# A change to a kernel

A Trainium2 kernel in raw Bass. Each change is traced through the code before it is run; then its result is given, and at the end why.

## The inputs

From the reference program:

~~~python
D_MODEL = 1024
BATCH = 1
SEQ = 256
DEPTH = 1
DEC_BATCH = 8
DEC_SEQ = 8
PAST_LEN = 2048
PAGE_SIZE = 128
GLA_HEADS = 4
GLA_DK = D_MODEL // 8
GLA_DV = D_MODEL // 4
GLA_KEY = GLA_HEADS * GLA_DK
GLA_VAL = GLA_HEADS * GLA_DV
GATE_RANK = 16
GATE_NORMALIZER = 16.0
GLA_CHUNK = 64
RMS_EPS = 1e-6
POOL_GROUPS = 4
POOL_WIDTH = D_MODEL // 2
POOL_GC = POOL_WIDTH // POOL_GROUPS
POOL_WINDOWS = (2, 4, 8, 16)
POOL_WMAX = 16
POOL_BUF = POOL_WMAX - 1
N_EXPERTS = 32
TOP_K = 4
D_FF = D_MODEL
SWIGLU_LIMIT = 7.0
GLU_ALPHA = 1.702
MOE_BLOCK = 128
LN_EPS = 1e-5
DEEPNORM_ALPHA = (2.0 * DEPTH) ** 0.25
DEEPNORM_BETA = (8.0 * DEPTH) ** -0.25
IN_SIZES = (GLA_KEY, GLA_KEY, GLA_VAL, GATE_RANK, GLA_VAL, POOL_WIDTH, D_MODEL, D_MODEL)
N_IN = sum(IN_SIZES)
kernel_name = 'gla_pool_gated_moe_deepnorm_step'
~~~

The reference program's inputs, by name, type and shape:

~~~text
x_prompt: float32 [1, 256, 1024]
x_sample: float32 [8, 8, 1024]
state_gla: float32 [1, 8, 4, 128, 256]
state_pool: float32 [1, 8, 15, 512]
w_in: float32 [1, 1024, 5648]
w_gk2: float32 [1, 16, 512]
b_gk: float32 [1, 512]
gla_norm_w: float32 [1, 256]
w_branch_gla: float32 [1, 1024, 1024]
w_pool_grp: float32 [1, 4, 128, 128]
pool_scale: float32 [1, 512]
w_branch_pool: float32 [1, 512, 1024]
b_gates: float32 [1, 2048]
w_out: float32 [1, 1024, 1024]
ln1_g: float32 [1, 1024]
ln1_b: float32 [1, 1024]
w_router: float32 [1, 1024, 32]
b_router: float32 [1, 32]
w_gu: float32 [1, 32, 1024, 2048]
b_gu: float32 [1, 32, 2048]
w_down: float32 [1, 32, 1024, 1024]
b_down: float32 [1, 32, 1024]
ln2_g: float32 [1, 1024]
ln2_b: float32 [1, 1024]
~~~

## The kernel

This version passes the check below. Parts that the changes do not touch are left out, as marked.

~~~python
from contextlib import ExitStack
import concourse.bass as bass
from concourse import mybir
D = 1024
KC = D // 128
NP, B, L = 256, 8, 8
NS = B * L
NT = NP + NS
HEADS, DK, DV = 4, 128, 256
C = 64
PBUF = 15
NE, TOPK = 32, 4
CAP = 64
PASSES = NT // CAP
RANKS = 24
# ... lines 16 to 18 left out
TILES = [(0, 128), (128, 128), (256, 64)]
# ... lines 20 to 23 left out
MORE = 4
MORE_AT = 12
SLOTS = MORE_AT + MORE
# ... lines 27 to 35 left out
UP_UNITS, DOWN_UNITS = KC, KC // 2
EXP_UNITS = UP_UNITS + DOWN_UNITS
# ... lines 38 to 61 left out
UNIT_SEQ = {unit_at(n): n for n in range(NE * EXP_UNITS)}
PERIOD = 4
# ... lines 64 to 117 left out
BR = DEC + 48
MISC = BR + 32
ARENA = MISC + 64
# ... lines 121 to 135 stand in the diff
LG = 13024
MX = 13120
RT = 13152
# ... lines 139 to 147 stand in the diff
    f32 = mybir.dt.float32
    i32 = mybir.dt.int32
    u32 = mybir.dt.uint32
    ALU = mybir.AluOpType
    ACT = mybir.ActivationFunctionType
    ds = bass.ds
    with ExitStack() as ctx:
        def sem(name):
            return ctx.enter_context(nc.semaphore(name))
        f32r = mybir.dt.float32r
        with nc.sbuf_tensor("arena_r", [128, ARENA], f32r) as ar_r, \
                nc.sbuf_tensor("ring_r", [128, MORE_AT, UNIT], f32r) as ring_r:
            pass
        ar = ctx.enter_context(nc.sbuf_tensor("arena", [128, ARENA], f32))
        ring = ctx.enter_context(nc.sbuf_tensor("ring", [128, MORE_AT, UNIT], f32))
        top_idx = ctx.enter_context(nc.sbuf_tensor("top_idx", [128, 8], u32))
        later = ctx.enter_context(nc.sbuf_tensor("later", [1, 2, RANKS], i32))
        n_later = ctx.enter_context(nc.sbuf_tensor("n_later", [1, 8], i32))
        ps = [ctx.enter_context(nc.psum_tensor(f"bank{i}", [128, 512], f32)) for i in range(8)]
        def reg(at, n, *dims, p=128, p0=0):
            v = ar[p0:p0 + p, at:at + n]
            if len(dims) == 1:
                v = v.rearrange("p (a b) -> p a b", a=dims[0])
            if len(dims) == 2:
                v = v.rearrange("p (a b c) -> p a b c", a=dims[0], b=dims[1])
            return v
        def cst(name, p=128, n=None):
            at, full = CST[name]
            return ar[0:p, CONST + at:CONST + at + (n or full)]
        ident = cst("ident")
        def reg_r(at, n, dim):
            return ar_r[:, at:at + n].rearrange("p (a b) -> p a b", a=dim)
# ... lines 180 to 210 left out
        wgrp = reg(SP + 512, 512, 4)
        wrt = reg(WRT, 256, KC)
        pool_out_p = ar[0:PBUF, SP + 1024:SP + 1536]
# ... lines 214 to 219 stand in the diff
        rows = ar[0:26, KE + 960:KE + 1088]
        bgu_rows = ar[0:NE, G:G + 2048]
        bdn_rows = ar[0:NE, BDR:BDR + D]
        gwt = ar[0:NE, GWT:GWT + NT]
        bgu = reg(BGU, 512, 16)
        cols = reg(COLS, 26)
        dec = reg(DEC, 48, HEADS)
# ... lines 227 to 243 stand in the diff
        lg = reg(LG, 3 * NE, 3)
        mx = reg(MX, 8)
        oh = reg(RT, 3 * TOPK * NE, 3, TOPK)
# ... lines 247 to 259 left out
        filled = [sem(f"slot{i}_filled") for i in range(SLOTS)]
# ... lines 261 to 325 left out
        y_centred = sem("y_centred")
        y_scaled = sem("y_scaled")
        dve_step = sem("dve_step")
# ... lines 329 to 335 stand in the diff
        slot_ready = sem("slot_ready")
        up_used = sem("up_used")
        down_used = sem("down_used")
        hg_ready = sem("hg_ready")
        hu_ready = sem("hu_ready")
        turned = sem("turned")
# ... lines 342 to 347 stand in the diff
        blk = sem("blk_step")
        def full(name):
            n = NO[name]
# ... lines 351 to 392 left out
        def slot_view(pos):
# ... lines 394 to 396 left out
            return reg(MORE_SLOTS + (s - MORE_AT) * UNIT, UNIT)
        def landed(n, m=None):
            s = POSITIONS[n % SLOTS]
            value = 16 * (MIX_FILLS[s] + n // SLOTS + 1)
            return filled[s], value if m is None else m * (16 * PERIOD * EXP_UNITS // SLOTS) + value
# ... lines 402 to 407 stand in the diff
            return view[:, :, NP:NT].rearrange("p h (c i) -> p h c i", i=L)
        ex = [ps[(i + 2) % 8] for i in range(8)]
        block = ctx.enter_context(nc.Block())
        @block.sync
        def _(sp):
            for t, (t0, n) in enumerate(TILES):
                src = x_p[0, t0:t0 + n, :] if t < 2 else x_s.rearrange("b s d -> (b s) d")
                sp.dma_start(xr[0:n, t, :], src).then_inc(x_in, 16)
            sp.dma_start(ident, c_cols[:, 0:128]).then_inc(ident_in, 16)
            for n, (kind, i) in enumerate(MIX_UNITS):
                if n == 1:
# ... lines 419 to 423 left out
                    for vec, count in ((b_gates, 16), (b_gk, 4), (gla_norm_w, 2), (pool_scale, 4)):
                        sp.dma_start(rows[at:at + count, :], vec[0, :].rearrange("(c p) -> c p", p=128)).then_inc(small_in, 16)
# ... lines 426 to 442 left out
            def load_unit(is_up, e, j, pos):
                s = POSITIONS[pos]
                dst = slot_view(pos)
                if is_up:
                    src = w_gu[0, ds(e, 1), j * 128:(j + 1) * 128, :].rearrange("e p n -> p (e n)")
                    sp.dma_start(dst, src).then_inc(filled[s], 16)
                else:
                    src = w_down[0, ds(e, 1), j * 256:(j + 1) * 256, :].rearrange("e (c p) n -> p (e c) n", p=128)
                    sp.dma_start(dst.rearrange("p (c n) -> p c n", c=2), src).then_inc(filled[s], 16)
            def next_unit(n, m=None):
                was_up, e, j = unit_at(n - SLOTS)
                count = e * (UP_UNITS if was_up else DOWN_UNITS) + j + 1
                if m is not None:
                    count = m * (PERIOD * (UP_UNITS if was_up else DOWN_UNITS)) + count
                sp.wait_ge(up_used if was_up else down_used, count)
# ... lines 458 to 468 left out
            first = UNIT_SEQ[(True, 3, 0)]
            for n in range(SLOTS, first):
                next_unit(n)
            with sp.Fori(0, (NE - 3) // PERIOD) as loop:
                m = sp.snap(loop)
                for n in range(first, first + PERIOD * EXP_UNITS):
                    next_unit(n, m)
            for n in range(first + (NE - 3) // PERIOD * PERIOD * EXP_UNITS, NE * EXP_UNITS):
                next_unit(n)
            sp.wait_ge(lists_ready, 1)
            count = sp.value_load(n_later[0:1, 0:1], min_val=0, max_val=RANKS)
            with sp.If(count > 0):
                with sp.Fori(0, count) as b:
# ... lines 482 to 488 stand in the diff
                else:
                    sp.wait_ge(ys_final, 2)
# ... lines 491 to 496 left out
        def _(pool):
# ... lines 498 to 500 left out
            pool.dma_start(brt, b_router[0:1, :].broadcast_to([128, NE])).then_inc(starts_in, 16)
# ... lines 502 to 526 left out
            for t, (t0, n) in enumerate(TILES):
# ... lines 528 to 530 left out
            pool.dma_start(ln1[0], ln1_g[0:1, :].broadcast_to([128, D])).then_inc(ln1_in, 16)
            pool.dma_start(ln1[1], ln1_b[0:1, :].broadcast_to([128, D])).then_inc(ln1_in, 16)
            pool.wait_ge(*full(("bb", 7)))
# ... lines 534 to 539 stand in the diff
            pool.wait_ge(ln2_in, 32)
            for t in range(2):
                pool.wait_ge(y_scaled, t + 1)
                for half in range(2):
                    part = y[:, t, half * 512:(half + 1) * 512]
                    nc.gpsimd.tensor_tensor(part, part, ln2[1][:, half * 512:(half + 1) * 512], ALU.add)\
                        .then_inc(y_final, 1)
        @block.tensor
        def _(pe):
            mm = nc.tensor.matmul
# ... lines 550 to 557 left out
            def weights_times(kind, i, rhs, chunks=KC, per_unit=2, between=None):
# ... lines 559 to 562 left out
                f0 = (i % per_unit) * 128
# ... lines 564 to 603 left out
            nc.tensor.transpose(o[:, 0:26], rows, ident[0:26, 0:26]).then_inc(full(("cols",))[0], 1)
# ... lines 605 to 659 left out
            for h in range(HEADS):
                outs = [claim(("o", h, vc)) for vc in range(2)]
                pe.wait_ge(ss_in[h], 16)
                def old_states(vc):
                    def one(b):
                        s0 = NP + b * L
# ... lines 666 to 672 left out
                for half in range(2):
                    o = claim(("kv", h, half))
                    for c2 in range(2):
                        p0 = half * C
# ... lines 677 to 683 left out
                for vc in range(2):
                    o = outs[vc]
                    f0 = h * DV + vc * 128
# ... lines 687 to 731 left out
            for g in range(4):
                pe.wait_ge(po_ready, g + 2)
                o = claim(("grp", g))
                mm(o[:, 0:NT], wgrp[:, g, :], po[:, g, :], start=True, stop=True).then_inc(full(("grp", g))[0], 1)
# ... lines 736 to 740 left out
            def turn_h(t, h_count):
                n = TILES[t][1]
                for half in range(2):
                    pe.wait_ge(h_ready, h_count + half)
                    o = claim(("ht", t, half))
                    for c in range(4):
                        f0 = (4 * half + c) * 128
# ... lines 748 to 756 left out
            def ranks(t, mask_count):
# ... lines 758 to 763 left out
                n = TILES[t][1]
                mm(o[:, 0:NE], cst("upto", p=n), msk[0:n, t, :], start=not before, stop=True)\
# ... lines 766 to 769 left out
            def first_gather(tiles, first):
                for c in range(KC):
# ... lines 772 to 778 stand in the diff
                pe.wait_ge(*unit_landed("out", j))
            samples_times("out", 0, ga, counted=merged)
# ... lines 781 to 799 left out
            ranks(1, 4)
            o = claim(("cnt",))
# ... lines 802 to 821 stand in the diff
                    for i in range(2):
                        for side in range(2):
                            last = mm(ex[i][side * CAP:(side + 1) * CAP, :], xgt[:, j, half * CAP:(half + 1) * CAP],
                                      w[:, i * D + side * 512:i * D + (side + 1) * 512],
                                      start=j == 0, stop=j == UP_UNITS - 1)
                    last.then_inc(up_used, 1)
            def turn_up(idx):
                pe.wait_ge(hg_ready, idx + 1)
                for c in range(4):
                    nc.tensor.transpose(ex[2][:, c * 128:(c + 1) * 128], hg[:, c * 128:(c + 1) * 128], ident)
                pe.wait_ge(hu_ready, idx + 1)
                for c in range(4):
                    last = nc.tensor.transpose(ex[3][:, c * 128:(c + 1) * 128], hu[:, c * 128:(c + 1) * 128], ident)
                last.then_inc(turned, 1)
            def expert_down(idx, where):
                pe.wait_ge(act_ready, idx + 1)
                for j in range(DOWN_UNITS):
                    pos, landing = where(j)
                    pe.wait_ge(*landing)
                    w = slot_view(pos).rearrange("p (c n) -> p c n", c=2)
                    for c in range(2):
                        for side in range(2):
                            last = mm(ex[4][side * CAP:(side + 1) * CAP, :], actt[:, 2 * j + c, :],
                                      w[:, c, side * 512:(side + 1) * 512], start=j == 0 and c == 0,
                                      stop=j == DOWN_UNITS - 1 and c == 1)
                    last.then_inc(down_used, 1)
            def units(is_up, e, m=None):
                def where(j):
# ... lines 850 to 888 stand in the diff
            released(1)
            pe.wait_ge(xgt_ready, 1)
            expert_up(units(True, 0), 0)
            pe.wait_ge(soft4_done, 1)
            o = claim(("gwt",))
            for t, (t0, n) in enumerate(TILES):
                last = nc.tensor.transpose(o[0:NE, t0:t0 + n], gw[0:n, t, :], ident[0:n, 0:n])
# ... lines 896 to 900 left out
            for t, (t0, n) in enumerate(TILES):
                for i in range(2):
# ... lines 903 to 928 stand in the diff
            steps = [0]
            def link(ins):
# ... lines 931 to 933 left out
            def high_part(n, half):
                act.wait_ge(filled[n % RING], 16 * (n // RING + 1))
                raw, hi, _ = parts(n)
                A(half_of(hi, half), half_of(raw, half), ACT.Copy).then_inc(high_ready, 1)
# ... lines 938 to 941 left out
            for c in range(KC):
                act.wait_ge(*full(("xt", c)))
                A(xt[0][:, c, :], bank(("xt", c))[:, 0:NT], ACT.Copy).then_inc(xt_high, 1)
# ... lines 945 to 948 left out
            A(wlr_parts[0].rearrange("p c (r n) -> p c r n", n=16), wlr.unsqueeze(2).broadcast_to([128, KC, 8, 16]),
              ACT.Copy).then_inc(wlr_high, 1)
            high_part(1, 0)
            high_part(1, 1)
            for i in range(4):
                act.wait_ge(*full(("k", i)))
                A(k[:, i, :], bank(("k", i))[:, 0:NT], ACT.Copy).then_inc(freed(("k", i)), 1)
                high_after(("k", i))
            act.wait_ge(*full(("lr",)))
            A(lrt, bank(("lr",))[0:16, 0:NT], ACT.Copy).then_inc(lr_ready, 1)
# ... lines 959 to 968 left out
            A(ee[:, :, :], ee[:, :, :], ACT.Ln, bias=1.0).then_inc(soft_ready, 1)
            act.wait_ge(xt_ready, KC)
# ... lines 971 to 978 left out
            A(qe[:, :, :], bb[:, :, :], ACT.Exp, scale=1.0 / 16).then_inc(exp_ready, 1)
            A(ke[:, :, :], bb[:, :, :], ACT.Exp, scale=-1.0 / 16).then_inc(exp_ready, 1)
            A(eb[:, :, :], ee[:, :, :], ACT.Exp, scale=1.0 / 16).then_inc(exp_ready, 1)
            A(bl[:, :, :], bl[:, :, :], ACT.Exp, scale=1.0 / 16).then_inc(exp_ready, 1)
            for j in range(1, 4):
                keep_v(j)
            for t, (t0, n) in enumerate(TILES):
                act.wait_ge(*full(("kt", t)))
                A(klt[0:n, t, :], bank(("kt", t))[0:n, :], ACT.Copy).then_inc(klt_ready, 1)
# ... lines 988 to 993 left out
            for h in range(HEADS):
                for i in (2 * h, 2 * h + 1):
                    act.wait_ge(*full(("g", i)))
                    A(gs[:, i, :], bank(("g", i))[:, 0:NT], ACT.Sigmoid).then_inc(sig_ready, 1)
# ... lines 998 to 1000 left out
                for vc in range(2):
                    act.wait_ge(*full(("o", h, vc)))
                    A(sq[:, vc, :], bank(("o", h, vc))[:, 0:NT], ACT.Square).then_inc(sq_ready, 1)
                    A(ot[:, 2 * h + vc, :], bank(("o", h, vc))[:, 0:NT], ACT.Copy).then_inc(freed(("o", h, vc)), 1)
# ... lines 1005 to 1017 left out
            for half in range(2):
                A(o_parts[0][:, 4 * half:4 * half + 4, :], ot[:, 4 * half:4 * half + 4, :], ACT.Copy).then_inc(o_high, 1)
# ... lines 1020 to 1031 left out
            for name, dst, n in ((("up",), pool_out_p, PBUF), (("us",), pool_out_s, NS)):
                act.wait_ge(*full(name))
                A(dst, bank(name)[0:n, :], ACT.Copy).then_inc(pool_out_ready, 1)
# ... lines 1035 to 1052 left out
            def turned_h(t):
                t0, n = TILES[t]
                for half in range(2):
                    act.wait_ge(*full(("ht", t, half)))
                    A(ot[:, 4 * half:4 * half + 4, t0:t0 + n],
                      bank(("ht", t, half))[:, 0:4 * n].rearrange("p (c n) -> p c n", n=n), ACT.Copy)\
                        .then_inc(ht_ready, 1)
            for i, t in enumerate(ORDER):
                n = TILES[t][1]
                act.wait_ge(var_ready, i + 1)
                A(rstd[0:n], mv[0:n, 1:2], ACT.Sqrt, bias=eps_ln[0:n]).then_inc(std_ready, 1)
                turned_h(t)
# ... lines 1065 to 1123 stand in the diff
                if t < 2:
                    act.wait_ge(y_centred, t + 1)
                    A(y[:, t, :], y[:, t, :], ACT.Copy, scale=rstd2[:, t:t + 1]).then_inc(y_scaled, 1)
        @block.vector
        def _(dve):
# ... lines 1129 to 1159 left out
            V.tensor_tensor(wlr_parts[1].rearrange("p c (r n) -> p c r n", n=16),
                            wlr.unsqueeze(2).broadcast_to([128, KC, 8, 16]),
                            wlr_parts[0].rearrange("p c (r n) -> p c r n", n=16), ALU.subtract).then_inc(wlr_ready, 1)
# ... lines 1163 to 1176 left out
            V.scalar_tensor_tensor(ee[:, :, :], bb[:, :, :], -1.0, bb[:, :, :], ALU.mult, ALU.max).then_inc(z_ready, 1)
# ... lines 1178 to 1183 left out
            for t, n in ((0, C), (1, L)):
                cum, dif, rest = by_chunk(ee, t), by_chunk(bb, t), by_chunk(bl, t)
# ... lines 1186 to 1194 left out
            V.tensor_tensor(qe[:, :, :], qe[:, :, :], q[:, :, :], ALU.mult).then_inc(qk_ready, 1)
            V.tensor_tensor(ke[:, :, :], ke[:, :, :], k[:, :, :], ALU.mult).then_inc(qk_ready, 1)
            low_after(("v", 1, 2))
            V.tensor_tensor(q[:, :, :], q[:, :, :], eb[:, :, :], ALU.mult).then_inc(qk_ready, 1)
            V.tensor_tensor(k[:, :, :], k[:, :, :], bl[:, :, :], ALU.mult).then_inc(qk_ready, 1)
# ... lines 1200 to 1220 left out
            for h in range(HEADS):
# ... lines 1222 to 1231 left out
                for c in range(4):
# ... lines 1233 to 1237 left out
                    else:
                        dve.wait_ge(sp_ready, 4 * h + c)
                        V.scalar_tensor_tensor(sp_st[:, h % 2, c, :], sp_st[:, h % 2, c - 1, :], dec[:, h, c:c + 1],
                                               src, ALU.mult, ALU.add).then_inc(sp_ready, 1)
# ... lines 1242 to 1267 left out
                V.tensor_tensor(ot[:, 2 * h:2 * h + 2, :], ot[:, 2 * h:2 * h + 2, :], gs[:, 2 * h:2 * h + 2, :],
                                ALU.mult).then_inc(ot_ready, 1)
            V.memset(up_pad[:, :, 0:PBUF], 0.0).then_inc(pads_zero, 1)
            for half in range(2):
                dve.wait_ge(o_high, half + 1)
                V.tensor_tensor(o_parts[1][:, 4 * half:4 * half + 4, :], ot[:, 4 * half:4 * half + 4, :],
                                o_parts[0][:, 4 * half:4 * half + 4, :], ALU.subtract).then_inc(o_split, 1)
# ... lines 1275 to 1296 left out
            for g in range(4):
# ... lines 1298 to 1312 left out
                V.scalar_tensor_tensor(po[:, g, NP:NT].rearrange("p (b s) -> p b s", s=L), cs[:, :, PBUF:], w,
                                       us_pad[:, g, :, PBUF:], ALU.mult, ALU.subtract).then_inc(po_ready, 1)
# ... lines 1315 to 1318 left out
            for g in range(4):
                dve.wait_ge(*full(("grp", g)))
                dve.wait_ge(pg_high, g + 1)
                V.scalar_tensor_tensor(pg[1][:, g, :], bank(("grp", g))[:, 0:NT], cols[:, 22 + g:23 + g], pg[0][:, g, :],
                                       ALU.mult, ALU.subtract).then_inc(pg_ready, 1)
# ... lines 1324 to 1329 left out
            for i in range(8):
# ... lines 1331 to 1334 left out
                V.tensor_tensor(ga[i], ga[i], gb[:, i, :], ALU.add).then_inc(merged, 1)
# ... lines 1336 to 1340 left out
            def scaled(dst, n, scale, bias, done):
                for half in range(2):
                    d = dst[:, half * 512:(half + 1) * 512]
                    V.scalar_tensor_tensor(d, d, scale, bias[0:n, half * 512:(half + 1) * 512],
                                           ALU.mult, ALU.add).then_inc(done, 1)
            def centred(src, dst, n, count, gain, scale):
                dve.wait_ge(ln_step, normed[0])
                V.bn_aggr(mv[0:n], st6[0:n, :, :]).then_inc(var_ready, 1)
                dve.wait_ge(var_ready, count)
                link(V.scalar_tensor_tensor(dst, src, mv[0:n, 0:1], gain[0:n], ALU.subtract, ALU.mult))
                dve.wait_ge(std_ready, count)
                return V.reciprocal(scale, scale)
            def route(i, t):
# ... lines 1354 to 1362 left out
                V.tensor_reduce(msk[0:n, t, :], oh[0:n, t, :, :].rearrange("p i e -> p e i"), mybir.AxisListType.X,
                                ALU.add).then_inc(mask_ready, 1)
# ... lines 1365 to 1368 left out
            def first_onehot(t):
                n = TILES[t][1]
                dve.wait_ge(*full(("rk", t)))
                V.tensor_tensor(rank[:, t, 0:NE], bank(("rk", t))[:, 0:NE], msk[:, t, :], ALU.mult)\
# ... lines 1373 to 1379 stand in the diff
            for s in range(2):
                dve.wait_ge(*full(("outs", s)))
                for side in range(2):
                    j = 2 * s + side
                    part = xr[0:NS, 2, j * 256:(j + 1) * 256]
                    last = V.scalar_tensor_tensor(part, part, ALPHA, bank(("outs", s))[side * NS:(side + 1) * NS, 0:256],
                                                  ALU.mult, ALU.add)
# ... lines 1387 to 1391 left out
            for t in range(2):
                for j in range(4):
                    dve.wait_ge(*full(("out", j, t)))
                    part = xr[:, t, j * 256:(j + 1) * 256]
# ... lines 1396 to 1409 left out
                        first_onehot(0).then_inc(onehot_early, 1)
                link(centred(xr[:, t, :], hrow[:, t, :], 128, t + 2, ln1[0], rstd))
                scaled(hrow[:, t, :], 128, rstd, ln1[1], h_ready)
# ... lines 1413 to 1427 stand in the diff
                V.tensor_copy(hu, ex[1][:, :]).then_inc(hu_ready, 1)
            def gated(idx, e, base, actt_read=None):
                dve.wait_ge(turned, idx + 1)
                for i, dst in ((0, g1), (1, u1)):
                    bias = bgu[:, 8 * i:8 * i + 8, ds(e, 1)].rearrange("p (h c) a -> p h c a", h=2)
                    V.tensor_tensor(dst.rearrange("p (h c) s -> p h c s", h=2),
                                    ex[2 + i][:, :].rearrange("p (c h s) -> p h c s", h=2, s=CAP),
                                    bias.broadcast_to([128, 2, 4, CAP]), ALU.add).then_inc(blk, 1)
                dve.wait_ge(blk, base + 1)
                V.tensor_scalar(g1[:, :, :], g1[:, :, :], LIMIT, None, ALU.min).then_inc(gate_ready, 1)
                dve.wait_ge(blk, base + 2)
                V.tensor_scalar(u1[:, :, :], u1[:, :, :], LIMIT, -LIMIT, ALU.min, ALU.max).then_inc(blk, 1)
                dve.wait_ge(blk, base + 3)
                dve.wait_ge(gate_ready, idx + 1)
                V.scalar_tensor_tensor(u1[:, :, :], u1[:, :, :], 1.0, g1[:, :, :], ALU.add, ALU.mult).then_inc(blk, 1)
                dve.wait_ge(blk, base + 4)
                dve.wait_ge(swish_ready, idx + 1)
                if actt_read is not None:
                    dve.wait_ge(down_used, actt_read)
                V.tensor_tensor(actt[:, :, :], u1[:, :, :], sg[:, :, :], ALU.mult).then_inc(act_ready, 1)
            def add_pieces(pair):
                for i in range(6):
                    t, half = i // 2, i % 2
# ... lines 1451 to 1473 stand in the diff
            dve.wait_ge(soft4_ready, 3)
            for t, (t0, n) in enumerate(TILES):
                last = V.reduce_sum(rsum[0:n, t:t + 1], sm[0:n, t, :], mybir.AxisListType.X)
            link(last)
            for t, (t0, n) in enumerate(TILES):
# ... lines 1479 to 1506 left out
            link(V.tensor_copy(later[0:1, 0, :], top24))
            V.tensor_scalar(later[0:1, 1, :], later[0:1, 0, :], NE - 1, None, ALU.bitwise_and).then_inc(lists_ready, 1)
            dve.wait_ge(lists_ready, 1)
            dve.sem_inc(freed(("cnt",)), 1)
            dve.wait_ge(*full(("gwt",)))
# ... lines 1512 to 1543 stand in the diff
            for t, (t0, n) in enumerate(TILES):
                for half in range(2):
# ... lines 1546 to 1573 left out
~~~

## The check

Each version is built for the chip and then run in the instruction-level simulator with its race detector on. The run must end, and the outputs must be finite and agree with the reference within bounds. A version can fail by a data race, a semaphore race, a deadlock, NaN or inf, wrong values, a read of memory that it has not written, or a refusal by the build. The simulator fills memory that was never written with NaN and refuses most reads of bytes that still belong to an earlier tile. The race detector takes semaphore waits and drains, with what follows from them, as order. Queue order serves between TensorE's matmuls and transposes, except in the row-tile case below; on another engine it does not order a compute instruction's write after an earlier compute instruction's read, whatever the distance. It also counts as data races, when nothing orders them, two engines on one PSUM bank and 32-partition quadrant, reads included; two matmuls from different row tiles of one tiling mode into one bank and quadrant; and two Pool instructions in which different Q7 cores both read or both write the same 16 partitions, the cores being counted from each operand's start partition. A wait on an engine's compute instruction covers its earlier compute instructions. Most reads of SBUF or PSUM bytes last written under another tensor's name are refused, padding included.

## Change 1, to the kernel above

~~~diff
--- before.py
+++ after.py
@@ -121,15 +121,12 @@
 H = 0
 Y = 3072
 XGT = 6144
-OHW = 7168
-ACTT = 7552
-G1 = 8064
 OH = 8704
-U1 = 9088
-SG = 9600
-HG = 10112
-HU = 10624
-RES = 11136
+SLOT_T = 9472
+ACTT = 10112
+G1 = 10624
+U1 = 11136
+SG = 11648
 RK = 12352
 GW = 12832
 MSK = 12928
@@ -139,9 +136,13 @@
 LISTS = 13536
 GWT = 14120
 BDR = 14440
-LN2 = BDR + D
-ST = LN2 + 2 * D
+HG = 15464
+HU = 15976
+RES = 16488
+WS = 17512
+RES_LOW = BDR
 MORE_SLOTS = 18432
+LN2 = MORE_SLOTS
 def build(nc, x_p, x_s, state_gla, state_pool, w_in, w_gk2, b_gk, gla_norm_w, w_bgla, w_grp, pool_scale,
           w_bpool, b_gates, w_out, ln1_g, ln1_b, w_router, b_router, w_gu, b_gu, w_down, b_down, ln2_g, ln2_b,
           c_cols, c_starts, c_lists, y_p, y_s, ngp, npp, ngs, nps):
@@ -214,6 +215,7 @@
         pool_out_s = ar[0:NS, SS:SS + 512]
         ln1 = (reg(KR, D), reg(BB, D))
         ln2 = (reg(LN2, D), reg(LN2 + D, D))
+        LN2_FREE = (NE - 1) * UP_UNITS + 1
         wlr = reg(KE, KC * 16, KC)
         wgk2 = ar[0:16, KE + 128:KE + 640]
         lrt = ar[0:16, KE + 640:KE + 960]
@@ -227,17 +229,17 @@
         brt = reg(BR, NE)
         hrow = reg(H, 3 * D, 3)
         y = reg(Y, 3 * D, 3)
-        xgt = reg(XGT, 1024, KC)
-        onehot = reg(OH, 3 * 128, 3)
-        onehot_w = reg(OHW, 3 * 128, 3)
+        xgt = reg(XGT, 2048, KC)
+        onehot = reg(OH, 768, 2, 3)
         actt = reg(ACTT, 512, KC)
         g1 = reg(G1, 512, KC)
         u1 = reg(U1, 512, KC)
         sg = reg(SG, 512, KC)
         hg = reg(HG, 512)
         hu = reg(HU, 512)
-        res = reg(RES, D)
-        slot_t = reg(ST, NT)
+        res_parts = (ar_r[:, RES:RES + D], ar_r[:, RES_LOW:RES_LOW + D])
+        slot_t = reg_r(SLOT_T, 2 * NT, 2)
+        slot_w = reg(WS, 2)
         rank = reg(RK, 3 * PASSES * NE, 3)
         gw = reg(GW, 3 * NE, 3)
         msk = reg(MSK, 3 * NE, 3)
@@ -329,7 +331,6 @@
         act_step = sem("act_step")
         onehot_early = sem("onehot_early")
         onehot_ready = sem("onehot_ready")
-        onehot_w_ready = sem("onehot_w_ready")
         gathered = sem("gathered")
         xgt_ready = sem("xgt_ready")
         slots_turned = sem("slots_turned")
@@ -342,6 +343,7 @@
         gate_ready = sem("gate_ready")
         swish_ready = sem("swish_ready")
         act_ready = sem("act_ready")
+        res_high = sem("res_high")
         res_ready = sem("res_ready")
         pieces = sem("pieces")
         added = sem("added")
@@ -402,6 +404,7 @@
         def landed_later(pos, b):
             s = POSITIONS[pos]
             return filled[s], b * 16 + 16 * (MIX_FILLS[s] + NE * EXP_UNITS // SLOTS + 1)
+        LATER_AT = SLOTS - EXP_UNITS
         def by_chunk(view, t):
             if t == 0:
                 return view[:, :, 0:NP].rearrange("p h (c i) -> p h c i", i=C)
@@ -482,7 +485,7 @@
                     e = sp.value_load(later[0:1, 1, ds(b, 1)], min_val=0, max_val=NE - 1)
                     sp.wait_ge(down_used, b * DOWN_UNITS + NE * DOWN_UNITS)
                     for j in range(EXP_UNITS):
-                        load_unit(j < UP_UNITS, e, j if j < UP_UNITS else j - UP_UNITS, j)
+                        load_unit(j < UP_UNITS, e, j if j < UP_UNITS else j - UP_UNITS, LATER_AT + j)
             for t, (t0, n) in enumerate(TILES):
                 if t < 2:
                     sp.wait_ge(y_final, 2 * t + 2)
@@ -534,6 +537,7 @@
             pool.dma_start(lists, c_lists).then_inc(late_in, 16)
             pool.wait_ge(*full(("lg", 1)))
             pool.dma_start(bdn_rows, b_down[0, :, :]).then_inc(bgu_in, 16)
+            pool.wait_ge(up_used, LN2_FREE)
             pool.dma_start(ln2[0], ln2_g[0:1, :].broadcast_to([128, D])).then_inc(ln2_in, 16)
             pool.dma_start(ln2[1], ln2_b[0:1, :].broadcast_to([128, D])).then_inc(ln2_in, 16)
             pool.wait_ge(stored, 16 * 2)
@@ -772,7 +776,7 @@
                     for t in tiles:
                         n = TILES[t][1]
                         last = mm(ex[6 + c // 4][:, (c % 4) * 128:(c % 4 + 1) * 128], hrow[0:n, t, c * 128:(c + 1) * 128],
-                                  onehot[0:n, t, :], start=first and t == tiles[0] and c % 4 == 0, stop=not first,
+                                  onehot[0:n, 0, t, :], start=first and t == tiles[0] and c % 4 == 0, stop=not first,
                                   skip_group_check=True)
                 return last
             for j in range(4):
@@ -802,20 +806,29 @@
             for t, (t0, n) in enumerate(TILES):
                 last = mm(o[0:1, 0:NE], cst("ones", p=n, n=1), msk[0:n, t, :], start=t == 0, stop=t == 2)
             last.then_inc(full(("cnt",))[0], 1)
-            def gather(pair_count):
-                pe.wait_ge(onehot_ready, pair_count)
+            def gather_pair(pair):
                 for c in range(KC):
                     for t, (t0, n) in enumerate(TILES):
                         last = mm(ex[6 + c // 4][:, (c % 4) * 128:(c % 4 + 1) * 128], hrow[0:n, t, c * 128:(c + 1) * 128],
-                                  onehot[0:n, t, :], start=t == 0, stop=t == 2)
+                                  onehot[0:n, pair, t, :], start=t == 0, stop=t == 2)
                 last.then_inc(gathered, 1)
-            def turn_slots(pair_count):
-                pe.wait_ge(onehot_w_ready, pair_count)
+            def gather_four(half):
+                for c in range(4):
+                    f0 = (4 * half + c) * 128
+                    for t, (t0, n) in enumerate(TILES):
+                        last = mm(ex[6 + c // 2][:, (c % 2) * 256:(c % 2 + 1) * 256], hrow[0:n, t, f0:f0 + 128],
+                                  onehot[0:n, :, t, :], start=t == 0, stop=t == 2)
+                last.then_inc(gathered, 1)
+            def turn_slots(pair):
                 for t, (t0, n) in enumerate(TILES):
-                    last = nc.tensor.transpose(ex[5][:, t0:t0 + n], onehot_w[0:n, t, :], ident[0:n, 0:n])
+                    nc.tensor.transpose(ex[5 + pair][:, t0:t0 + n], onehot[0:n, pair, t, :], ident[0:n, 0:n])
+                for t, (t0, n) in enumerate(TILES):
+                    last = mm(ex[5 + pair][:, NT:NT + NE], onehot[0:n, pair, t, :], gw[0:n, t, :], start=t == 0, stop=t == 2)
                 last.then_inc(slots_turned, 1)
-            def expert_up(where, half):
+            def expert_up(where, half, rest=None):
                 for j in range(UP_UNITS):
+                    if rest is not None and j == UP_UNITS // 2:
+                        pe.wait_ge(xgt_ready, rest)
                     pos, landing = where(j)
                     pe.wait_ge(*landing)
                     w = slot_view(pos)
@@ -850,39 +863,63 @@
                     n = UNIT_SEQ[(is_up, e, j)]
                     return n % SLOTS, landed(n, m)
                 return where
-            def scatter(pair, blocks):
+            def scatter(pair, of_quad, blocks, quads):
                 pe.wait_ge(res_ready, blocks)
-                pe.wait_ge(slot_ready, pair + 1)
+                pe.wait_ge(slot_ready, quads)
                 for i in range(6):
                     t, half = i // 2, i % 2
-                    t0, n = TILES[t]
+                    t0 = (0, 128, NT - 128)[t]
                     if i >= 3:
                         pe.wait_ge(added, pair * 6 + i - 2)
-                    mm(ex[5 + i % 3][0:n, :], slot_t[:, t0:t0 + n], res[:, half * 512:(half + 1) * 512],
-                       start=True, stop=True).then_inc(pieces, 1)
-            def pair_of_blocks(p, m=None, first=False, last=False):
-                pair = p if m is None else m * 2 + p
-                e = 2 * p if m is None else m * 4 + 2 * p
+                    for a in range(2):
+                        last = mm(ex[5 + i % 3][:, :], slot_t[:, of_quad, t0:t0 + 128],
+                                  res_parts[a][:, half * 512:(half + 1) * 512], start=a == 0, stop=a == 1)
+                    last.then_inc(pieces, 1)
+            def first_pair(q, m=None, first=False):
+                quad = q if m is None else m + q
+                e = 4 * q if m is None else m * 4 + 4 * q
                 turn_up(e)
                 if not first:
-                    scatter(pair - 1, e)
-                expert_up(units(True, 2 * p + 1, m), 1)
-                turn_slots(pair + 1)
+                    pe.wait_ge(added, quad * 12 - 6)
+                    scatter(quad * 2 - 1, 1, e, quad)
+                expert_up(units(True, 4 * q + 1, m), 1)
+                if first:
+                    pe.wait_ge(onehot_ready, 2)
+                else:
+                    pe.wait_ge(added, quad * 12)
+                turn_slots(0)
+                turn_slots(1)
+                expert_down(e, units(False, 4 * q, m))
+                if first:
+                    pe.wait_ge(slot_ready, 1)
+                    gather_pair(1)
+                turn_up(e + 1)
+                if first:
+                    pe.wait_ge(xgt_ready, 2)
+                expert_up(units(True, 4 * q + 2, m), 2)
+                pe.wait_ge(res_ready, e + 1)
+                expert_down(e + 1, units(False, 4 * q + 1, m))
+            def second_pair(q, m=None, last=False):
+                quad = q if m is None else m + q
+                e = 4 * q + 2 if m is None else m * 4 + 4 * q + 2
+                turn_up(e)
+                scatter(quad * 2, 0, e, quad + 1)
+                expert_up(units(True, 4 * q + 3, m), 3)
                 if last:
                     pe.wait_ge(act_ready, e + 1)
                     turn_up(e + 1)
+                    expert_down(e, units(False, 4 * q + 2, m))
                 else:
-                    if not first:
-                        pe.wait_ge(added, pair * 6)
-                    gather(pair + 2)
-                expert_down(e, units(False, 2 * p, m))
-                if not last:
+                    pe.wait_ge(onehot_ready, quad + 3)
+                    pe.wait_ge(added, quad * 12 + 6)
+                    gather_four(0)
+                    expert_down(e, units(False, 4 * q + 2, m))
+                    pe.wait_ge(xgt_ready, quad * 2 + 3)
+                    gather_four(1)
                     turn_up(e + 1)
-                if not last:
-                    pe.wait_ge(xgt_ready, pair + 2)
-                    expert_up(units(True, 2 * p + 2, m), 0)
+                    expert_up(units(True, 4 * q + 4, m), 0, rest=quad * 2 + 4)
                 pe.wait_ge(res_ready, e + 1)
-                expert_down(e + 1, units(False, 2 * p + 1, m))
+                expert_down(e + 1, units(False, 4 * q + 3, m))
             pe.wait_ge(onehot_ready, 1)
             first_gather(ORDER[2:], False).then_inc(gathered, 1)
             released(0)
@@ -903,26 +940,30 @@
                     mm(ex[2 + 2 * t + i][0:n, :], gwt[:, t0:t0 + n], bdn_rows[:, i * 512:(i + 1) * 512],
                        start=True, stop=True).then_inc(yb_full, 1)
             pe.wait_ge(yb_used, 6)
-            pair_of_blocks(0, first=True)
-            with pe.Fori(0, NE // PERIOD - 1) as loop:
+            first_pair(0, first=True)
+            second_pair(0)
+            with pe.Fori(0, NE // PERIOD - 2) as loop:
                 m = pe.snap(loop)
-                pair_of_blocks(1, m)
-                pair_of_blocks(2, m)
-            pair_of_blocks(NE // 2 - 1, last=True)
-            scatter(NE // 2 - 1, NE)
+                first_pair(1, m)
+                second_pair(1, m)
+            first_pair(NE // PERIOD - 1)
+            second_pair(NE // PERIOD - 1, last=True)
+            pe.wait_ge(added, 6 * (NE // 2 - 1))
+            scatter(NE // 2 - 1, 1, NE, NE // 4)
             pe.wait_ge(lists_ready, 1)
             count = pe.value_load(n_later[0:1, 0:1], min_val=0, max_val=RANKS)
             with pe.If(count > 0):
                 with pe.Fori(0, count) as loop:
                     b = pe.snap(loop)
                     pe.wait_ge(added, b * 6 + 6 * (NE // 2))
-                    gather(b + NE // 2 + 1)
-                    turn_slots(b + NE // 2 + 1)
+                    pe.wait_ge(onehot_ready, b + NE // 4 + 2)
+                    gather_pair(0)
                     pe.wait_ge(xgt_ready, b + NE // 2 + 1)
-                    expert_up(lambda j: (j, landed_later(j, b)), 0)
+                    expert_up(lambda j: (LATER_AT + j, landed_later(LATER_AT + j, b)), 0)
                     turn_up(b + NE)
-                    expert_down(b + NE, lambda j: (UP_UNITS + j, landed_later(UP_UNITS + j, b)))
-                    scatter(b + NE // 2, b + NE + 1)
+                    turn_slots(0)
+                    expert_down(b + NE, lambda j: (LATER_AT + UP_UNITS + j, landed_later(LATER_AT + UP_UNITS + j, b)))
+                    scatter(b + NE // 2, 0, b + NE + 1, b + NE // 4 + 1)
         @block.scalar
         def _(act):
             A = nc.scalar.activation
@@ -1065,59 +1106,82 @@
                 act.wait_ge(ht_ready, 2 * i + 2)
                 for half in range(2):
                     act.sem_inc(freed(("ht", t, half)), 1)
-            def keep_gathered(count):
+            def keep_pair(pair, count):
                 act.wait_ge(gathered, count)
-                A(xgt[:, 0:4, :], ex[6][:, :].rearrange("p (c s) -> p c s", s=128), ACT.Copy)
-                A(xgt[:, 4:8, :], ex[7][:, :].rearrange("p (c s) -> p c s", s=128), ACT.Copy).then_inc(xgt_ready, 1)
-            def keep_slots(count):
+                s0 = pair * 128
+                A(xgt[:, 0:4, s0:s0 + 128], ex[6][:, :].rearrange("p (c s) -> p c s", s=128), ACT.Copy)
+                A(xgt[:, 4:8, s0:s0 + 128], ex[7][:, :].rearrange("p (c s) -> p c s", s=128), ACT.Copy).then_inc(xgt_ready, 1)
+            def keep_four(half, count):
+                act.wait_ge(gathered, count)
+                c0 = 4 * half
+                A(xgt[:, c0:c0 + 2, :], ex[6][:, :].rearrange("p (c s) -> p c s", s=256), ACT.Copy)
+                A(xgt[:, c0 + 2:c0 + 4, :], ex[7][:, :].rearrange("p (c s) -> p c s", s=256), ACT.Copy).then_inc(xgt_ready, 1)
+            def keep_slots(pair, count, cols_of):
                 act.wait_ge(slots_turned, count)
-                A(slot_t, ex[5][:, 0:NT], ACT.Copy).then_inc(slot_ready, 1)
+                for half in range(2):
+                    p0 = half * CAP
+                    A(slot_w[p0:p0 + CAP, pair:pair + 1], ex[5 + pair][p0:p0 + CAP, ds(cols_of[half], 1)], ACT.Copy)
+                return A(slot_t[:, pair, :], ex[5 + pair][:, 0:NT], ACT.Copy)
             def keep_gate(idx):
                 act.wait_ge(up_used, (idx + 1) * UP_UNITS)
                 A(hg, ex[0][:, :], ACT.Copy).then_inc(hg_ready, 1)
             def swish(idx):
                 act.wait_ge(gate_ready, idx + 1)
                 A(sg[:, :, :], g1[:, :, :], ACT.Sigmoid, scale=GLU_ALPHA).then_inc(swish_ready, 1)
-            def keep_output(idx, half):
+            def keep_output(idx, pair, half):
                 act.wait_ge(down_used, (idx + 1) * DOWN_UNITS)
+                p0 = half * CAP
                 for side in range(2):
-                    last = A(res[half * CAP:(half + 1) * CAP, side * 512:(side + 1) * 512],
-                             ex[4][side * CAP:(side + 1) * CAP, :], ACT.Copy)
-                last.then_inc(res_ready, 1)
-            def pair_of_blocks(pair, last=False):
-                e = pair * 2
+                    last = A(res_parts[0][p0:p0 + CAP, side * 512:(side + 1) * 512],
+                             ex[4][side * CAP:(side + 1) * CAP, :], ACT.Copy, scale=slot_w[p0:p0 + CAP, pair:pair + 1])
+                last.then_inc(res_high, 1)
+            def quad_of_blocks(quad, first=False, last=False):
+                e = quad * 4
                 swish(e)
                 keep_gate(e + 1)
-                keep_slots(pair + 1)
+                keep_slots(0, quad * 2 + 1, (NT + e, NT + e + 1))
+                keep_slots(1, quad * 2 + 2, (NT + e + 2, NT + e + 3)).then_inc(slot_ready, 1)
+                act.wait_ge(slot_ready, quad + 1)
+                keep_output(e, 0, 0)
+                if first:
+                    keep_pair(1, 2)
+                swish(e + 1)
+                keep_gate(e + 2)
+                keep_output(e + 1, 0, 1)
+                swish(e + 2)
+                keep_gate(e + 3)
+                if last:
+                    swish(e + 3)
+                else:
+                    keep_four(0, quad * 2 + 3)
+                keep_output(e + 2, 1, 0)
                 if not last:
-                    keep_gathered(pair + 2)
-                if last:
-                    swish(e + 1)
-                keep_output(e, 0)
-                if not last:
-                    swish(e + 1)
-                    keep_gate(e + 2)
-                keep_output(e + 1, 1)
+                    keep_four(1, quad * 2 + 4)
+                    swish(e + 3)
+                    keep_gate(e + 4)
+                keep_output(e + 3, 1, 1)
             for i, t in enumerate(ORDER):
                 n = TILES[t][1]
                 act.wait_ge(max_ready, i + 1)
                 A(sm[0:n, t, :], lg[0:n, t, 0:4], ACT.Exp).then_inc(soft4_ready, 1)
-            keep_gathered(1)
+            keep_pair(0, 1)
             keep_gate(0)
-            pair_of_blocks(0)
-            with act.Fori(1, NE // 2 - 1) as pair:
-                pair_of_blocks(act.snap(pair))
-            pair_of_blocks(NE // 2 - 1, last=True)
+            quad_of_blocks(0, first=True)
+            with act.Fori(1, NE // 4 - 1) as quad:
+                quad_of_blocks(act.snap(quad))
+            quad_of_blocks(NE // 4 - 1, last=True)
             act.wait_ge(lists_ready, 1)
             count = act.value_load(n_later[0:1, 0:1], min_val=0, max_val=RANKS)
             with act.If(count > 0):
                 with act.Fori(0, count) as loop:
                     b = act.snap(loop)
-                    keep_gathered(b + NE // 2 + 1)
-                    keep_slots(b + NE // 2 + 1)
+                    e = act.value_load(later[0:1, 1, ds(b, 1)], min_val=0, max_val=NE - 1)
+                    keep_pair(0, b + NE // 2 + 1)
                     keep_gate(b + NE)
                     swish(b + NE)
-                    keep_output(b + NE, 0)
+                    keep_slots(0, b + NE // 2 + 1, (NT + e, NT + e)).then_inc(slot_ready, 1)
+                    act.wait_ge(slot_ready, b + NE // 4 + 1)
+                    keep_output(b + NE, 0, 0)
             for t, (t0, n) in enumerate(TILES):
                 act.wait_ge(var_ready, t + 4)
                 A(rstd2[0:n, t:t + 1], mv[0:n, 1:2], ACT.Sqrt, bias=eps_ln[0:n]).then_inc(std_ready, 1)
@@ -1373,7 +1437,7 @@
                     .then_inc(freed(("rk", t)), 1)
                 dve.wait_ge(freed(("rk", t)), NO[("rk", t)] // 8 + 1)
                 for e in range(2):
-                    last = V.tensor_scalar(onehot[0:n, t, e * CAP:(e + 1) * CAP], cst("iota64", p=n),
+                    last = V.tensor_scalar(onehot[0:n, 0, t, e * CAP:(e + 1) * CAP], cst("iota64", p=n),
                                            rank[0:n, t, e:e + 1], None, ALU.is_equal)
                 return last
             dve.wait_ge(ln1_in, 32)
@@ -1413,15 +1477,17 @@
             dve.wait_ge(h_ready, 6)
             route(2, 1)
             first_onehot(1).then_inc(onehot_ready, 1)
-            def make_onehot(half, col):
+            def make_onehot(pair, half, col):
                 for t, (t0, n) in enumerate(TILES):
-                    last = V.tensor_scalar(onehot[0:n, t, half * CAP:(half + 1) * CAP], cst("iota64", p=n),
+                    last = V.tensor_scalar(onehot[0:n, pair, t, half * CAP:(half + 1) * CAP], cst("iota64", p=n),
                                            rank[0:n, t, ds(col, 1)], None, ALU.is_equal)
                 return last
-            def make_onehot_w(half, col, e):
+            def make_four(e):
                 for t, (t0, n) in enumerate(TILES):
-                    last = V.tensor_scalar(onehot_w[0:n, t, half * CAP:(half + 1) * CAP], cst("iota64", p=n),
-                                           rank[0:n, t, ds(col, 1)], gw[0:n, t, ds(e, 1)], ALU.is_equal, ALU.mult)
+                    last = V.tensor_tensor(onehot[0:n, :, t, :].rearrange("p a (h s) -> p a h s", h=2),
+                                           cst("iota64", p=n).unsqueeze(1).unsqueeze(1).broadcast_to([n, 2, 2, CAP]),
+                                           rank[0:n, t, ds(e, 4)].rearrange("p (a h b) -> p a h b", a=2, b=1)
+                                           .broadcast_to([n, 2, 2, CAP]), ALU.is_equal)
                 return last
             def keep_up(idx):
                 dve.wait_ge(up_used, (idx + 1) * UP_UNITS)
@@ -1451,23 +1517,41 @@
                     n = TILES[t][1]
                     dve.wait_ge(pieces, pair * 6 + i + 1)
                     part = y[0:n, t, half * 512:(half + 1) * 512]
-                    V.tensor_tensor(part, part, ex[5 + i % 3][0:n, :], ALU.add).then_inc(added, 1)
-            def pair_of_blocks(pair, first=False, last=False):
-                e = pair * 2
+                    V.tensor_tensor(part, part, ex[5 + i % 3][128 - n:, :], ALU.add).then_inc(added, 1)
+            def low_output(idx, pair, half):
+                dve.wait_ge(res_high, idx + 1)
+                p0 = half * CAP
+                for side in range(2):
+                    f0 = side * 512
+                    last = V.scalar_tensor_tensor(res_parts[1][p0:p0 + CAP, f0:f0 + 512], ex[4][side * CAP:(side + 1) * CAP, :],
+                                                  slot_w[p0:p0 + CAP, pair:pair + 1], res_parts[0][p0:p0 + CAP, f0:f0 + 512],
+                                                  ALU.mult, ALU.subtract)
+                last.then_inc(res_ready, 1)
+            def quad_of_blocks(quad, first=False, last=False):
+                e = quad * 4
                 gated(e, e, e * 4)
                 if not first:
-                    add_pieces(pair - 1)
-                    dve.wait_ge(slots_turned, pair)
-                make_onehot_w(0, e, e)
-                make_onehot_w(1, e + 1, e + 1).then_inc(onehot_w_ready, 1)
+                    add_pieces(quad * 2 - 1)
+                keep_up(e + 1)
+                low_output(e, 0, 0)
+                gated(e + 1, e + 1, e * 4 + 4)
+                keep_up(e + 2)
+                low_output(e + 1, 0, 1)
+                gated(e + 2, e + 2, e * 4 + 8)
+                add_pieces(quad * 2)
                 if not last:
-                    dve.wait_ge(gathered, pair + 1)
-                    make_onehot(0, e + 2)
-                    make_onehot(1, e + 3).then_inc(onehot_ready, 1)
-                keep_up(e + 1)
-                gated(e + 1, e + 1, e * 4 + 4, actt_read=(e + 1) * DOWN_UNITS if last else None)
+                    dve.wait_ge(gathered, quad * 2 + 2)
+                    dve.wait_ge(slots_turned, quad * 2 + 2)
+                    make_four(e + 4).then_inc(onehot_ready, 1)
+                keep_up(e + 3)
                 if not last:
-                    keep_up(e + 2)
+                    low_output(e + 2, 1, 0)
+                gated(e + 3, e + 3, e * 4 + 12, actt_read=(e + 3) * DOWN_UNITS if last else None)
+                if last:
+                    low_output(e + 2, 1, 0)
+                else:
+                    keep_up(e + 4)
+                low_output(e + 3, 1, 1)
             for p in range(1, PASSES):
                 last = V.tensor_scalar(rank[:, :, p * NE:(p + 1) * NE], rank[:, :, 0:NE], -float(CAP * p), None, ALU.add)
             link(last)
@@ -1512,32 +1596,34 @@
             V.tensor_copy(gwt, bank(("gwt",))[0:NE, 0:NT]).then_inc(gwt_ready, 1)
             dve.wait_ge(gwt_ready, 1)
             dve.sem_inc(freed(("gwt",)), 1)
+            make_onehot(1, 0, 2)
+            make_onehot(1, 1, 3).then_inc(onehot_ready, 1)
             keep_up(0)
             for t, (t0, n) in enumerate(TILES):
                 for i in range(2):
                     dve.wait_ge(yb_full, 2 * t + i + 1)
                     V.scalar_tensor_tensor(y[0:n, t, i * 512:(i + 1) * 512], hrow[0:n, t, i * 512:(i + 1) * 512], ALPHA,
                                            ex[2 + 2 * t + i][0:n, :], ALU.mult, ALU.add).then_inc(yb_used, 1)
-            pair_of_blocks(0, first=True)
-            with dve.Fori(1, NE // 2 - 1) as pair:
-                pair_of_blocks(dve.snap(pair))
-            pair_of_blocks(NE // 2 - 1, last=True)
+            quad_of_blocks(0, first=True)
+            with dve.Fori(1, NE // 4 - 1) as quad:
+                quad_of_blocks(dve.snap(quad))
+            quad_of_blocks(NE // 4 - 1, last=True)
             add_pieces(NE // 2 - 1)
             count = dve.value_load(n_later[0:1, 0:1], min_val=0, max_val=RANKS)
             with dve.If(count > 0):
                 dve.wait_ge(slots_turned, NE // 2)
-                V.memset(onehot[:, :, CAP:], 0.0)
-                V.memset(onehot_w[:, :, CAP:], 0.0)
-                V.memset(res[CAP:, :], 0.0)
+                V.memset(onehot[:, 0, :, CAP:], 0.0)
+                for part in res_parts:
+                    V.memset(part[CAP:, :].bitcast(f32), 0.0)
                 with dve.Fori(0, count) as loop:
                     b = dve.snap(loop)
                     col = dve.value_load(later[0:1, 0, ds(b, 1)], min_val=0, max_val=NE * PASSES - 1)
                     e = dve.value_load(later[0:1, 1, ds(b, 1)], min_val=0, max_val=NE - 1)
                     dve.wait_ge(slots_turned, b + NE // 2)
-                    make_onehot(0, col).then_inc(onehot_ready, 1)
-                    make_onehot_w(0, col, e).then_inc(onehot_w_ready, 1)
+                    make_onehot(0, 0, col).then_inc(onehot_ready, 1)
                     keep_up(b + NE)
                     gated(b + NE, e, b * 4 + NE * 4)
+                    low_output(b + NE, 0, 0)
                     add_pieces(b + NE // 2)
             dve.wait_ge(ln2_in, 32)
             dve.wait_ge(added, 6 * (NE // 2))
~~~

### Trace

1. The diff in order.
   - Constants: XGT grows to 2048 columns and OH to 768. SLOT_T, ACTT, G1, U1, SG, HG, HU and RES move. WS is new, RES_LOW lies on BDR, and LN2 lies on the first MORE slot.
   - Views: `res_parts` and `slot_t` go through `ar_r`; `slot_w` is new.
   - Semaphores: `onehot_w_ready` goes, `res_high` comes.
   - SP: later units use positions 4 to 15.
   - Pool: ln2 loads wait for `up_used` 249.
   - PE: gathers go by four experts, `turn_slots` uses ex5/ex6 and adds a gate-weight matmul, and scatter has two float32r passes.
   - ACT: `keep_four`, `slot_w`, scaled `keep_output`, quads.
   - DVE: `make_four`, `low_output`, quads, later memsets.

2. Layout. XGT is 6144..8192, OH 8704..9472, SLOT_T 9472..10112, ACTT ..10624, G1 ..11136, U1 ..11648, SG ..12160 (RK starts at 12352). BDR is 14440..15464, HG ..15976, HU ..16488, RES ..17512, WS ..17514, MORE_SLOTS 18432. No overlap except the deliberate two. The total does not grow. What the mixing phase kept at 7168..8192 is left out.

3. RES_LOW on BDR: can `low_output(0)` overwrite `bdn_rows` while PE reads it? DVE waits `yb_full` up to 6 before the first quad, so those matmuls are over. The bytes are then written and read as `arena_r`; `slot_t` likewise. The names agree.

4. LN2 on a slot. PE's order is still up0, up1, down0, up2, down1 and so on, ending up31, down30, down31. Of 384 units the last 16 are up31 (368..375), down30 and down31. 368 % 16 = 0, so up31's unit 0 is the last at position 0, and its matmuls raise `up_used` to 31*8+1 = 249. The width is 2*1024 = one 2048 unit. That fits if `POSITIONS[0]` is 12; that line is left out. Later loads use positions 4..15, so they avoid position 0. `landed_later` counts 24 fills plus one per block, right for any position. The next Pool line after the ln2 and `stored` waits is `pool.wait_ge(ln2_in, 32)`, so the late wait delays no supplier of PE.

5. Quad 0, first pair. up1 gives `up_used` 16. `onehot_ready` is 1 from routing, then 2 from `make_onehot(1, 1, 3)`, before `keep_up(0)`. `turn_slots` writes ex5 and ex6, freed by `yb_used` 6. ACT runs swish(0), keep_gate(1), both `keep_slots`, `slot_ready` 1. PE runs down0, waits `slot_ready` 1, and gathers into ex6/ex7 (`gathered` 2). ACT keeps output 0, then `keep_pair(1, 2)` gives `xgt_ready` 2 for up2. DVE runs gated(0), keep_up(1), low_output(0), giving `res_ready` 1 before down1 overwrites ex4. No cycle.

6. Quad 0, second pair. scatter(0) needs `res_ready` 2, from keep_output(1) and low_output(1), neither waiting on it. Its first three banks are free by `slot_ready` 1 and `xgt_ready` 2. The fourth piece waits `added` 1, supplied by `add_pieces(0)` after gated(2), whose `turned` 3 is already given. `make_four(4)` waits `gathered` 2 and `slots_turned` 2, so both readers of onehot are done; `onehot_ready` becomes 3, PE's `quad + 3`. `gather_four(0)` gives `gathered` 3, keep_four gives `xgt_ready` 3, and `gather_four(1)` gives 4.

7. Can keep_four overwrite xgt under a reader? Chunks 0..3 are written only after `gathered` 3, issued after expert_up(3). Chunks 4..7 may be written while up4 reads chunks 0..3; `pe.wait_ge(xgt_ready, rest)` with 4 stands at j = 4. Disjoint, closed.

8. Middle trip, m = 0, quad 1. PE waits `added` 6, scatter(1) needs `res_ready` 4 and `slot_ready` 1, then PE waits `added` 12. Only then does `turn_slots` touch ex5/ex6 (`slots_turned` 3, 4). ACT's new writes of `slot_t` and `slot_w` follow it, so they follow old scatter reads and DVE's low_output(3), covered by `added` 12. The DVE rewrite of onehot waits `gathered` 4 and `slots_turned` 4. `PERIOD * EXP_UNITS` = 48 units is three fills per slot, which `landed` adds per m. PE's m = 0..5 gives quads 1..6, matching the other engines' 1..6.

9. Last quad. PE waits `act_ready` 31, then turn_up(31), down30, `res_ready` 31, down31. DVE gated(31) waits `down_used` 124, exactly after down30, and only then runs low_output(30). ACT does swish(31) before keep_output(30). down31 needs `act_ready` 32 and `res_ready` 31, both reachable.

10. Bank ex4: ACT reads, then DVE reads. `res_high` orders DVE after ACT, and `res_ready` orders the next expert_down. actt's rewrite follows `res_high`, hence `down_used`, or the explicit 124. For u1, gated(i) waits `turned`, which PE raises after waiting the previous `act_ready`. The DVE rewrite is thus ordered after its own read.

11. Same-engine WAR on `slot_w`: ACT reads it as scale, DVE reads it after `res_high`, and PE's `added` wait precedes the turning that permits the rewrite. The first use follows `act.wait_ge(slot_ready, quad + 1)`, covering the small copies.

12. Values. The matmul of onehot with gw over tiles gives each slot its token's gate for column e; ACT picks e or e+1 by partition half, and e+2 or e+3 for pair 1. Empty slots get 0. High is rounded to float32r and low is the remainder; slot_t holds 0 and 1. Tile 2 uses columns 192..319, and DVE reads rows `128 - n:` = 64..127, tokens 256..319. `start` at column 320 clears bits, not the transposed data.

13. Legality. `make_four` has three free dims, as has the PSUM operand in `gated`. `low_output` has one SBUF tensor and its pointer scalar at the same p0, so no quadrant mismatch between SBUF inputs. Writes to ex banks are PE's only. The gather width is 256 and the scatter width 512, each within the one bank that the Trainium skill's PSUM page allows a matmul. ACT takes input at partition 0 or 64 with scale at p0; the Trainium skill names no rule against it.

14. Later loop, b = 0. `onehot_ready`: 2 + 7 = 9, then 10 = 0+8+2. `gathered` and `xgt_ready`: 2 + 14 = 16, then 17. `slots_turned` 16, then 17; `slot_ready` 8, then 9. The memsets of half 1 follow `add_pieces(15)`, whose `pieces` waits end scatter(15). They clear both res parts as float32 views of the same tensor; zero is exact in float32r. Whether the builder accepts an unrounded producer there is not shown.

15. Weighing. Every count, bank handover and overwrite traced closes. The riskiest new access is ln2 over a live weight slot, closed by `pool.wait_ge(up_used, LN2_FREE)` as far as the printed lines go. Next is `keep_four` into xgt, closed by the `rest` wait. The remaining doubt lies in left-out positions, old arena tenants and the bitcast memset. The forecast is a pass.

Verdict before the run: it passes the check (chance of passing: 73 in 100).

### Result

The version passed the check. It also gave the right result on a Trainium2 chip.

## Why change 1 passed

A near version read memory that it had not written, or went out of bounds:

~~~text
RuntimeError: Attempt to read data for sbuf tensor arena (id: 8) accessed memory that's potentially conflicting with
  - arena_r (line 159, 
~~~

From that version to this one:

~~~diff
--- before.py
+++ after.py
@@ -238,5 +238,4 @@
         hg = reg(HG, 512)
         hu = reg(HU, 512)
-        res = reg(RES, D)
         res_parts = (ar_r[:, RES:RES + D], ar_r[:, RES_LOW:RES_LOW + D])
         slot_t = reg_r(SLOT_T, 2 * NT, 2)
@@ -1526,5 +1525,5 @@
                     f0 = side * 512
                     last = V.scalar_tensor_tensor(res_parts[1][p0:p0 + CAP, f0:f0 + 512], ex[4][side * CAP:(side + 1) * CAP, :],
-                                                  slot_w[p0:p0 + CAP, pair:pair + 1], res[p0:p0 + CAP, f0:f0 + 512],
+                                                  slot_w[p0:p0 + CAP, pair:pair + 1], res_parts[0][p0:p0 + CAP, f0:f0 + 512],
                                                   ALU.mult, ALU.subtract)
                 last.then_inc(res_ready, 1)
@@ -1615,6 +1614,6 @@
                 dve.wait_ge(slots_turned, NE // 2)
                 V.memset(onehot[:, 0, :, CAP:], 0.0)
-                V.memset(res[CAP:, :], 0.0)
-                V.memset(reg(RES_LOW, D)[CAP:, :], 0.0)
+                for part in res_parts:
+                    V.memset(part[CAP:, :].bitcast(f32), 0.0)
                 with dve.Fori(0, count) as loop:
                     b = dve.snap(loop)
~~~

The easiest break was the alias pair `ar` and `ar_r`, two tensor names over the same bytes. `keep_output` writes the high part under `arena_r`, through `res_parts[0]`. `low_output` reads it back on DVE one step later to form the remainder. This version reads `res_parts[0][p0:p0 + CAP, f0:f0 + 512]`, the writer's own name, after `dve.wait_ge(res_high, idx + 1)`.

The near version read `res[p0:p0 + CAP, f0:f0 + 512]`, where `res = reg(RES, D)` is a view of `arena`. Its message is a read for tensor `arena` that potentially conflicts with `arena_r`. The instruction is not named; likely it is the first `low_output`. The wait and the addresses are unchanged between the versions; what differs is the tensor through which the bytes are read.

The check's statement decides: most reads of bytes last written under another tensor's name are refused. This is a rule of the checker.

The memsets changed for the same reason. PE reads both parts through `ar_r`, and `part[CAP:, :].bitcast(f32)` keeps that name, whereas `res[CAP:, :]` would write as `arena`. That second refusal was not run in isolation. The near version on a chip was also not run; its bytes and order are the same.

The trace in hindsight. The forecast was right. Steps 3 and 14 come nearest to the deciding point: the low part and the memsets stay under `arena_r`. No step traces the DVE read of the high part by name, and step 15 ranks the ln2 load as riskiest instead. Recounted and confirmed: `up_used` 249, `added` 12, `down_used` 124, `onehot_ready` 10, `slot_ready` 9. Steps 2 and 4 rest on left-out lines, the old tenants of 7168..8192 and `POSITIONS[0]`; the pass settles both for the simulator. The build also accepted the bitcast memset that step 14 left open, and the chip gave the right result.

To carry over. When a change splits a value into float32r parts through an aliasing tensor, check for each part that every reader and every clearing memset uses the tensor name that the writer used, including the read that forms the remainder.
